# A change to a kernel

A Trainium2 kernel in Tile. Each change is traced through the code before it is run; then its result is given, and at the end why.

## The inputs

From the reference program:

~~~python
D_MODEL = 1024
BATCH = 1
SEQ = 512
DEPTH = 2
CTX_LEN = 256
GRID_W = 64
HEAD_DIM = 64
ROPE_THETA = 10000.0
QBLK = 128
EPS = 1e-6
A_HEADS = (D_MODEL // 2) // HEAD_DIM
A_KV_HEADS = A_HEADS // 4
A_WIDTH = A_HEADS * HEAD_DIM
B_WIDTH = D_MODEL - A_WIDTH
CONV_WIDTH = 31
AB_IN = A_WIDTH + 2 * A_KV_HEADS * HEAD_DIM + 2 * B_WIDTH
C_HEADS = (D_MODEL // 2) // HEAD_DIM
C_KV_HEADS = C_HEADS // 4
C_WIDTH = C_HEADS * HEAD_DIM
WINDOW = 128
D_WIDTH = D_MODEL - C_WIDTH
POOL_SIZES = (2, 4, 8, 16)
POOL_GROUP_WIDTH = D_WIDTH // len(POOL_SIZES)
CD_IN = C_WIDTH + 2 * C_KV_HEADS * HEAD_DIM + D_WIDTH
N_EXPERT_GROUPS = 4
EXPERTS_PER_GROUP = 8
N_EXPERTS = N_EXPERT_GROUPS * EXPERTS_PER_GROUP
TOP_K_INNER = 2
D_EXPERT = D_MODEL // 2
MOE_BLOCK = 128
kernel_name = 'hybrid_dit_gqa_conformer_swa_pool_hmoe'
~~~

The reference program's inputs, by name, type and shape:

~~~text
x: float32 [1, 512, 1024]
c: float32 [1, 1024]
ctx: float32 [1, 256, 1024]
c_ctx: float32 [1024]
mod_w: float32 [2, 1024, 6144]
mod_b: float32 [2, 6144]
ln1_g: float32 [2, 1024]
ln2_g: float32 [2, 1024]
w_in_ab: float32 [1, 1024, 1792]
w_out_ab: float32 [1, 1024, 1024]
q_norm_a: float32 [1, 64]
k_norm_a: float32 [1, 64]
conv_w: float32 [1, 31, 512]
conv_b: float32 [1, 512]
conv_ln_g: float32 [1, 512]
conv_ln_b: float32 [1, 512]
w_in_cd: float32 [1, 1024, 1280]
w_out_cd: float32 [1, 1024, 1024]
q_norm_c: float32 [1, 64]
k_norm_c: float32 [1, 64]
sink_c: float32 [1, 8]
pool_w: float32 [1, 4, 128, 128]
pool_scale: float32 [1, 512]
rt_grp_w: float32 [2, 1024, 4]
rt_grp_b: float32 [2, 4]
rt_exp_w: float32 [2, 1024, 32]
rt_exp_b: float32 [2, 32]
ex_gate: float32 [2, 32, 1024, 512]
ex_up: float32 [2, 32, 1024, 512]
ex_down: float32 [2, 32, 512, 1024]
~~~

## The kernel

This version passes the check below. Parts that the changes do not touch are left out, as marked.

~~~python
from contextlib import ExitStack
import concourse.bass as bass
import concourse.tile as tile
from concourse import mybir
from concourse._compat import with_exitstack
F32 = mybir.dt.float32
F32R = mybir.dt.float32r
BF = mybir.dt.bfloat16
I32 = mybir.dt.int32
AF = mybir.ActivationFunctionType
OP = mybir.AluOpType
AX = mybir.AxisListType
# ... lines 13 to 16 left out
D = 1024
KT = D // 128
# ... lines 19 to 23 left out
NE, NG, EPG, FE = 32, 4, 8, 512
# ... lines 25 to 48 left out
def hybrid_dit_kernel(ctx: ExitStack, tc: tile.TileContext, a, out, dbg=None):
# ... lines 50 to 54 left out
    keep = ctx.enter_context(tc.tile_pool(name="keep", bufs=1))
# ... lines 56 to 67 left out
        def add(self, pool, name, n):
            self.free += [(pool, f"{name}{i}") for i in range(n)]
# ... lines 70 to 89 left out
    def X(t):
        return Xs[t]
    def x_tiles(*ts):
        if 0 in ts:
            xa = keep.tile([128, XT, D], F32, tag="X0", name="X0", bufs=1)
            Xs.update((t, xa[:, t, :]) for t in range(XT))
        for t in range(XT, TT):
            if t in ts:
                Xs[t] = keep.tile([128, D], F32, tag=f"X{t}", name=f"X{t}", bufs=1)
# ... lines 99 to 124 left out
    def tok(t):
        return slice(t * 128, (t + 1) * 128)
    def gemv(l, ch, w):
        ps = sm("mps")
# ... lines 129 to 134 left out
        rows = keep.tile([128, 512], F32, tag="mrows", name="mrows", bufs=1)
        nc.vector.tensor_copy(rows, ps)
        def finish():
            pt = sm("mpt")
            for b in range(4):
                nc.tensor.matmul(pt[:, 2 * b:2 * b + 2], rows[:, b * 128:(b + 1) * 128], C("s2"), start=True, stop=True)
# ... lines 141 to 149 left out
    rowD = [{n: dram.tile([2, D], F32, name=f"row{n}{l}") for n in ("g1", "A2", "B2", "g2")} for l in range(2)]
    def mod_rows(l, name, src):
        ps = sm("gps")
# ... lines 153 to 159 left out
        ps = sm("bps")
# ... lines 161 to 166 left out
    def row_bcast(l, name, r, dst):
        nc.sync.dma_start(dst, rowD[l][name][r:r + 1, :].to_broadcast([128, D]))
# ... lines 169 to 178 left out
    def rstd_of(work, src, junk):
        return rpow(work, square_sum(work, src, junk), 1, 1.0 / D)
    class Split:
# ... lines 182 to 187 left out
        def high(self, t):
            hi = pages.new("wh", F32R)
            nc.scalar.activation(hi, t, AF.Copy)
# ... lines 191 to 220 left out
    def qk_norm(l, t, ps, withq, v, work, room=None, fill=lambda n: None):
# ... lines 222 to 234 left out
        nc.scalar.activation(v[:, t, :], ps[:, 640:768], AF.Copy)
        ss = work.tile([128, 10], F32, tag="qss", name="qss", bufs=2)
        nc.vector.tensor_reduce(ss[:, :nh], t1[:, :nh, :], AX.X, OP.add)
# ... lines 238 to 241 left out
    def qk_rotate(l, t, n0, qn, W, mid):
# ... lines 243 to 262 left out
        if withq:
            nc.scalar.activation(qs[:, :, 0, :].bitcast(F32R), qn[:, 0:8, :], AF.Copy)
        nc.scalar.activation(ks[:, :, 0:2, :].bitcast(F32R), kn, AF.Copy)
# ... lines 266 to 269 left out
    def qk_trans(t, parts, QS, KS):
        qs, ks = parts
        pq = []
        if qs is not None:
            for g in range(2):
# ... lines 275 to 277 left out
                nc.scalar.activation(QS(t)[:, 4 * g:4 * g + 4, :], ps.rearrange("p (j n) -> p j n", j=4), AF.Copy)
# ... lines 279 to 282 left out
    class Attention:
        def __init__(self, l, work, units, QS, KS, v, oT, extra, between=lambda i: None):
# ... lines 285 to 287 left out
            for i in range(n + 2):
# ... lines 289 to 317 left out
                if q:
                    nc.scalar.activation(self.out(q["j"], q["t"]), q["o"][:, 0:128], AF.Copy)
# ... lines 320 to 324 left out
        def scores(self, u):
# ... lines 326 to 334 left out
            u["span"] = slice(k0, 768)
# ... lines 336 to 349 left out
        def maxi(self, u, h):
            nm = u["nm"][:, h:h + 1]
            nc.vector.tensor_reduce(nm, u["S"][h][:, u["span"]], AX.X, OP.max, negate=True)
# ... lines 353 to 380 left out
        def evac(self, u, g):
            if g < len(u["tp"]):
                ps, c0, n = u["tp"][g]
                dst, src = u["pT"][:, c0:c0 + n, :], ps[:, :n * 128].rearrange("p (c n) -> p c n", n=128)
                nc.scalar.activation(dst, src, AF.Copy)
# ... lines 386 to 392 left out
    hD = [dram.tile([NTK, D], F32, name=f"hD{l}") for l in range(2)]
    yD = [dram.tile([NTK * 4, 512], F32, name=f"yD{l}") for l in range(2)]
    A2s = [None, None]
    class OutProj:
        def __init__(self, l, work, tiles, wo, feat, pre_a, pre_b, after_products, router, more):
# ... lines 398 to 401 left out
            for r in range(1 - l, -1, -1):
                for name in ("g1", "A2", "B2")[:3 - 2 * l]:
                    b = self.b[name, r] = pages.new(name) if r else work.tile([128, D], F32, name=f"{name}b")
# ... lines 405 to 450 left out
        def parts(self, t):
# ... lines 452 to 455 left out
            for src in self.feat(t):
                n = src.shape[1]
                nc.scalar.activation(fh[:, o:o + n, :], src, AF.Copy)
# ... lines 459 to 465 left out
                        nc.tensor.matmul(s["ps"][:, h * 512:(h + 1) * 512], f[x][:, k, :], self.wo[h](p, k, 0, 512),
                                         start=(k == 0 and c == 0), stop=(k == KT - 1 and c == 2))
            if k1 == KT:
                pages.done([f[1]])
        def chain_a(self, t, s):
            work, r = self.work, 0 if t < XT else 1
            tmp = s["tmp"] = work.tile([128, D], F32, tag="otmp", name="otmp", bufs=1)
            for h in range(2):
                c = slice(h * 512, (h + 1) * 512)
                nc.vector.tensor_tensor(tmp[:, c], s["ps"][:, c], self.b["g1", r][:, c], OP.mult)
                nc.vector.tensor_tensor(X(t)[:, c], X(t)[:, c], tmp[:, c], OP.add)
        def chain_b(self, t, s):
            r = 0 if t < XT else 1
            hT = s["hT"] = self.work.tile([128, KT, 128], F32, tag="h2T", name="h2T", bufs=1)
            for h in range(2):
                tp = sm("h2p")
                for i in range(4):
                    k = h * 4 + i
                    nc.tensor.transpose(tp[:, i * 128:(i + 1) * 128], X(t)[:, k * 128:(k + 1) * 128], ident)
                for i in range(4):
# ... lines 486 to 489 left out
                    else:
                        nc.scalar.activation(hT[:, k, :], src, AF.Copy, scale=g)
            s["rs"] = rstd_of(self.work, X(t), s["tmp"])
# ... lines 493 to 498 left out
        def rows_a(self, t, s, eng):
            s["x2"] = self.work.tile([128, D], F32, tag="x2", name="x2", bufs=1)
            if self.l == 0:
                eng.tensor_tensor(s["x2"], X(t), self.b["A2", 0 if t < XT else 1], OP.mult)
        def rows_b(self, t, s):
# ... lines 504 to 506 left out
            else:
                nc.scalar.activation(x2, X(t), AF.Copy, scale=s["rs"][:, 0:1])
# ... lines 509 to 518 left out
    def proj(ps, h, tk, w, o, n, ks=range(KT)):
        for k in ks:
            for c, (x, p) in enumerate(((0, 0), (0, 1), (1, 0))):
                nc.tensor.matmul(ps[:, o:o + n], h(x, k, tk), w(p, k, 0, n), start=(k == 0 and c == 0),
# ... lines 523 to 550 left out
    class Conv:
# ... lines 552 to 554 left out
        def add(self, ct):
            acc, glu, w = self.acc[:, ct, :], self.glu, lambda i: convp[:, ct, i:i + 1]
            def first():
                self.started.add(ct)
                nc.vector.tensor_scalar(acc, glu[:, ct, 0:CW], w(0), w(TAPS), op0=OP.mult, op1=OP.add)
            def tap(i):
                nc.vector.scalar_tensor_tensor(acc, glu[:, ct, i:i + CW], w(i), acc, OP.mult, OP.add)
            def ptap(i):
                if i == TAPS - PTAPS:
                    if ct >= 2:
                        self.merge(ct - 2)
                    self.part[ct] = self.work.tile([128, CW], F32, tag="part", name="part", bufs=2)
                    nc.scalar.activation(self.part[ct], glu[:, ct, i:i + CW], AF.Copy, scale=w(i))
                else:
                    t = self.work.tile([128, CW], F32, tag="prod", name="prod", bufs=2)
                    nc.scalar.activation(t, glu[:, ct, i:i + CW], AF.Copy, scale=w(i))
                    nc.gpsimd.tensor_tensor(self.part[ct], self.part[ct], t, OP.add)
            self.v += [first] + [lambda i=i: tap(i) for i in range(1, TAPS - PTAPS)]
            self.p += [lambda i=i: ptap(i) for i in range(TAPS - PTAPS, TAPS)]
# ... lines 574 to 586 left out
    def products_done(wo, feats, then):
# ... lines 588 to 590 left out
        then()
    def mixer_ab(more, after_products):
        with pool_of("m0") as m0:
            pages.add(m0, "M", 4)
            acc = m0.tile([128, 4 * CW], F32, name="acc")
            xn = [pages.new("xn") for _ in range(3)] + [acc[:, i * D:(i + 1) * D] for i in range(3)]
# ... lines 597 to 618 left out
            with pool_of("m0r", "right") as mr, pool_of("m0h") as mh:
# ... lines 620 to 625 left out
                with pool_of("m0b") as work:
                    def last(i):
# ... lines 628 to 631 left out
                    wo = mixer_ab_att(work, lambda t: hi[:, :, tok(t)], KS, v, oT, conv, last_q, last)
# ... lines 633 to 639 left out
        for t in range(TT):
            dump(f"X0{t}", X(t))
        return slot
    def mixer_ab_in(work, xn, hi, v, glu, conv):
        la = keep.tile([128, 5, NTK], F32R, tag="X0", name="la", bufs=1)
        lows = [la[:, k, :] for k in range(5)]
        lows += [keep.tile([128, NTK], F32R, tag=f"X{t}", name=f"l{t}", bufs=1) for t in range(XT, TT)]
        def h(x, k, tk):
            return lows[k][:, tk] if x else hi[:, k, tk]
# ... lines 649 to 686 left out
        def mm_u(ct, b, ps, w, ks):
            col = (2 * (ct % 2) + b) * 128
            for k in ks:
                for c, (p, x) in enumerate(((0, 0), (0, 1), (1, 0))):
                    for o, n in ((0, NX), (NX, NC)):
                        nc.tensor.matmul(ps[:, o:o + n], w(p, k, col, 128), h(x, k, slice(o, o + n)),
# ... lines 693 to 792 left out
        def last(i):
            qk_trans(seq[i], Q[i], lambda t: hi[:, :, tok(t)], la)
            pages.done(rooms[i])
        return [lambda i=i: last(i) for i in (4, 5)], la
    mods = []
    def mixer_ab_att(work, QS, KS, v, oT, conv, last_q, last):
# ... lines 799 to 805 left out
        def rows():
# ... lines 807 to 811 left out
        def extra(i):
# ... lines 813 to 820 left out
            if i % 2 == 0 and n < len(jobs):
# ... lines 822 to 824 left out
                if n == 4:
                    fin.append(rows)
# ... lines 827 to 842 left out
            if len(units) - 2 <= i <= len(units):
                last(i - len(units) + 2)
# ... lines 845 to 863 left out
    class Router:
# ... lines 865 to 876 left out
        def select(self, t):
            T, LG = self.temp, self.LG[:, t, :]
            gl, el = LG[:, 0:4], LG[:, 4:36].rearrange("p (g e) -> p g e", g=NG)
            gm, sc, g2, pen, em = T(1, "gm"), T(4, "sc"), T(1, "g2"), T(4, "pen"), T(NE, "em")
            nc.vector.tensor_reduce(gm, gl, AX.X, OP.max)
            nc.vector.scalar_tensor_tensor(sc, gl, gm, C("r4"), OP.is_ge, OP.mult)
            nc.vector.tensor_reduce(g2, sc, AX.X, OP.max)
            nc.vector.tensor_scalar(pen, sc, g2, NEG, op0=OP.is_lt, op1=OP.mult)
            nc.vector.tensor_tensor(em.rearrange("p (g e) -> p g e", g=NG), el, pen[:, :, None].to_broadcast([128, NG, EPG]), OP.add)
            for k in range(2):
                m, sc2, b, o = self.m[:, k, t:t + 1], T(NE, "sc2"), T(1, "b"), self.O[:, 2 * t + k, :]
                nc.vector.tensor_reduce(m, em, AX.X, OP.max)
                nc.vector.scalar_tensor_tensor(sc2, em, m, C("r32"), OP.is_equal, OP.mult)
                nc.vector.tensor_reduce(b, sc2, AX.X, OP.max)
# ... lines 891 to 899 left out
        def ranks(self, t):
# ... lines 901 to 909 left out
            nc.vector.tensor_reduce(rank, rk, AX.X, OP.add)
# ... lines 911 to 930 left out
        def finish(self):
            val, T = self.val, self.temp
            tk, row = (T(2 * NE, n).rearrange("p (b e) -> p b e", b=2) for n in ("tk", "row"))
            nc.vector.scalar_tensor_tensor(tk, val[:, :, 1, :], 128.0, val[:, :, 0, :], OP.mult, OP.add)
            for q in range(2):
                src = tk[q * 64:(q + 1) * 64].rearrange("p b (g q i) -> p b g q i", g=2, q=2)[:, :, :, q, :]
# ... lines 937 to 945 left out
            nc.vector.scalar_tensor_tensor(sidx, tk, 4.0, row, OP.mult, OP.add)
        def weights(self, work):
            nt, gl = self.nt, self.LG[:, :, 0:4]
            T = lambda shape, name: work.tile([128] + shape, F32, name=name)
            gm, gd, gs, d, ex = T([nt], "wgm"), T([nt, 4], "wgd"), T([nt], "wgs"), T([nt], "wd"), T([nt], "wex")
            nc.vector.tensor_reduce(gm, gl, AX.X, OP.max)
# ... lines 952 to 955 left out
            nc.vector.tensor_reduce(gs, gd, AX.X, OP.add)
# ... lines 957 to 959 left out
        def slots(self, pool, work):
            nt, val = self.nt, self.val
            self.iota = pool.tile([128, nt * 128], F32, name="iotaf")
            it = work.tile([128, nt * 128], I32, tag="ys", name="iotai", bufs=1)
            nc.gpsimd.iota(it, pattern=[[1, nt * 128]], base=0, channel_multiplier=0)
            nc.gpsimd.tensor_copy(self.iota, it)
            self.tokp = pool.tile([128, 2, NE // 2], F32, name="tokp")
            nc.vector.tensor_copy(self.tokp, gidx)
# ... lines 968 to 979 left out
            self.ws = pool.tile([128, 2, NE], F32, name="ws")
            nc.vector.tensor_copy(self.ws, ps[:, :2 * NE].rearrange("p (b e) -> p b e", b=2))
    order = [g * EPG + i for i in range(EPG) for g in range(NG)]
    def when(count, engines, body):
        c = nc.values_load(count, engines=engines, min_val=0, max_val=2 * NTK,
                           skip_runtime_bounds_check_because="a count of at most two assignments a token")
        with tc.If(c > BLK):
            body()
    def moe(run, tail):
        l, nt = run.l, run.nt
        with pool_of(f"moe{l}") as pool:
            pages.add(pool, "S", NS[l])
            run.pools.append(pool)
            r = run.route
            run.ahead(FIRST[1])
            run.buffers(pool)
            dump(f"LG{l}", r.LG.rearrange("p t n -> p (t n)"))
            dump(f"cnt{l}", cnti)
            with pool_of(f"moew{l}") as run.wp:
                run.main()
            tail()
            pages.drop(pool)
    class Experts:
        def __init__(self, l, nt, pools):
            self.l, self.nt, self.ntok, self.g2b, self.pools = l, nt, nt * 128, [], pools
            self.W, self.stores = {}, []
            self.queue = [(0, 0), (0, 1)]
            for n in range(1, NE):
                self.queue += [(n, 0), (n, 1)] + [(n - 1, 2)] * (n > 1) + [(0, 2)] * (n == 1)
            self.queue = [(n, i, p) for n, i in self.queue + [(NE - 1, 2)] for p in range(4)]
        def router(self, work):
            self.route.work = work
            return self.route
        def ahead(self, most=None, spare=0, queue=nc.sync):
            while self.queue and most != 0 and len(pages.free) > spare and any(p[0] in self.pools for p in pages.free):
                n, i, p = self.queue.pop(0)
                t = pages.new("w", pools=self.pools)
                self.W.setdefault((n, i), []).append(t)
                queue.dma_start(t, a["ex"][self.l, order[n], i, p])
                most = most and most - 1
        def used(self, *chunks):
            for c in chunks:
                pages.done(self.W.pop(c))
            self.ahead()
        def buffers(self, pool):
            self.pool = pool
            self.gu = big("gu")[:, :].rearrange("p (b n) -> p b n", b=2)
            self.yy = big("yy")[:, :].rearrange("p (b n) -> p b n", b=2)
            self.Xg = [[pool.tile([128, D], F32, name=f"Xg{b}{i}") for i in range(n)] for b, n in ((0, 3), (1, 1))]
            for t in self.Xg[0] + self.Xg[1]:
                nc.scalar.activation(t, zeros.to_broadcast([128, D]), AF.Copy)
            for ps in (self.gu, self.yy):
                nc.scalar.activation(ps.rearrange("p b n -> p (b n)"), zeros.to_broadcast([128, D]), AF.Copy)
        def gather(self, dst, idx):
            nc.gpsimd.indirect_dma_start(out=dst[:, :], out_offset=None, in_=hD[self.l][:self.ntok, :],
                                         in_offset=bass.IndirectOffsetOnAxis(ap=idx, axis=0),
                                         bounds_check=self.ntok - 1, oob_is_err=False)
        def scatter(self, b, idx):
            ys = self.wp.tile([128, 512], F32, tag=f"ys{b}", name=f"ys{b}", bufs=(3, 1)[b])
            nc.scalar.activation(ys, self.yy[:, b, :], AF.Copy)
            return lambda: self.store(ys, idx)
        def store(self, ys, idx):
            st = nc.gpsimd.indirect_dma_start(out=yD[self.l][:4 * self.ntok, :],
                                              out_offset=bass.IndirectOffsetOnAxis(ap=idx, axis=0),
                                              in_=ys[:, :], in_offset=None, bounds_check=4 * self.ntok - 1, oob_is_err=False)
            for s in self.stores:
                tc.declare_no_dep(st.ins, s, reason="rows of other assignments")
            self.stores.append(st.ins)
        def scaled(self, dst, b, w, c):
            rows = slice(c * 64, (c + 1) * 64)
            nc.vector.scalar_tensor_tensor(dst, self.yy[rows, b, :], w[rows], self.g2b[0][rows, c * 512:(c + 1) * 512], OP.mult, OP.mult)
        def add(self, t, c, ps):
            x = X(t)[:, c * 512:(c + 1) * 512]
            nc.vector.tensor_tensor(x, x, ps, OP.add)
        def result(self, n):
            e, rows = order[n], slice(n % 2 * 64, (n % 2 + 1) * 64)
            ys = self.wp.tile([128, D], F32, tag="ys", name="ys", bufs=1)
            for c in range(2):
                self.scaled(ys[rows, c * 512:(c + 1) * 512], 0, self.route.ws[:, 0, e:e + 1], c)
            return ys
# ... lines 1060 to 1066 stand in the diff
        def onehot(self, tk):
            oh = self.wp.tile([128, self.ntok], F32R, tag="oh", name="oh", bufs=1)
            nc.vector.tensor_scalar(oh, self.route.iota, tk, None, op0=OP.is_equal)
            return oh
# ... lines 1071 to 1083 stand in the diff
            oh = self.onehot(tk)
            for c in range(2):
                self.scaled(ys[c * 64:(c + 1) * 64], b, w, c)
            nc.scalar.activation(hi, ys, AF.Copy)
            nc.gpsimd.tensor_tensor(lo, ys, hi.bitcast(F32), OP.subtract)
            for t in range(self.nt):
                for c in range(2):
                    rows = slice(c * 64, (c + 1) * 64)
                    ps = sm("cmb")
                    for i, y in enumerate((hi, lo)):
                        nc.tensor.matmul(ps, oh[rows, tok(t)], y[rows], start=(i == 0), stop=(i == 1))
                    self.add(t, c, ps)
        def transposed(self, src, b, n):
            xt = self.wp.tile([128, KT, 128], F32, tag=f"xt{b}", name=f"xt{b}", bufs=n)
            for h in range(2):
                ps = sm("xtp")
                for k in range(4):
                    nc.tensor.transpose(ps[:, k * 128:(k + 1) * 128], src[:, (h * 4 + k) * 128:(h * 4 + k + 1) * 128], ident)
                if self.l == 1:
                    modulate_T(1, 0, h, ps, xt)
                    continue
                dst = xt[:, h * 4:h * 4 + 4, :]
                ps = ps.rearrange("p (k n) -> p k n", k=4)
                if h:
                    nc.vector.tensor_copy(dst, ps)
                else:
                    nc.scalar.activation(dst, ps, AF.Copy)
            return xt
        def mm_gate_up(self, b, xt, q, w):
            for k in range(KT):
                for c in range(2):
                    nc.tensor.matmul(self.gu[c * 64:(c + 1) * 64, b, :], xt[:, k, q * 64:(q + 1) * 64],
                                     w[k][:, c * 512:(c + 1) * 512], start=(k == 0), stop=(k == KT - 1))
        def hidden(self, nb, tag="hh"):
            sg = self.wp.tile([128, 2, 256], F32, tag="sg", name="sg", bufs=1)
            hh = self.wp.tile([128, 2, 256], F32, tag=tag, name="hh", bufs=1)
            nc.scalar.activation(sg[:, :nb], self.gu[:, :nb, 0:256], AF.Silu)
            nc.vector.tensor_tensor(hh[:, :nb], sg[:, :nb], self.gu[:, :nb, 256:512], OP.mult)
            return hh
        def hidden_T(self, hh, nb):
            ps = sm("htp")
            for b in range(nb):
                for c in range(2):
                    nc.tensor.transpose(ps[:, (2 * b + c) * 128:(2 * b + c + 1) * 128], hh[:, b, c * 128:(c + 1) * 128], ident)
            t = self.wp.tile([128, 2, 2, 2, 64], F32, tag="ht", name="ht", bufs=1 + self.l)
            nc.vector.tensor_copy(t[:, :nb].rearrange("p b c g n -> p (b c g n)"), ps[:, :nb * 256])
            return t
        def mm_down(self, b, t, w):
            for f in range(4):
                for c in range(2):
                    nc.tensor.matmul(self.yy[c * 64:(c + 1) * 64, b, :], t[:, b, f % 2, f // 2, :],
                                     w[f][:, c * 512:(c + 1) * 512], start=(f == 0), stop=(f == 3))
        def main(self):
            W, Xg = self.W, self.Xg
            xT, hT = {}, {}
            NP = NE // 2
            def pair_col(t, m):
                c = (m % 2) * 8 + m // 2
                return t[:, c:c + 1]
            def gather0(m):
                self.gather(Xg[0][m % 3], pair_col(gidx[:, 0], m))
            def gather1(m):
                c = (m % 2) * 8 + m // 2
                when(cntp[0:1, c:c + 1], [POOL], lambda: self.gather(Xg[1][0], pair_col(gidx[:, 1], m)))
            def trans(m, b):
                xT[m, b] = self.transposed(Xg[b][m % 3 if b == 0 else 0], b, 2 - b)
            def down(n, then=lambda: None):
                t, e, r = hT.pop(n), order[n], self.route
                self.mm_down(0, t, W[n, 2])
                then()
                if self.l == 0:
                    when(cnti[0:1, e:e + 1], [PE], lambda: self.mm_down(1, t, W[n, 2]))
                    self.used((n, 2))
                    self.scatter(0, sidx[:, 0, e:e + 1])()
# ... lines 1158 to 1172 stand in the diff
            gather0(2)
            self.ahead(queue=nc.gpsimd)
            self.route.weights(self.wp)
            over = self.overflow(self.pool, self.route.cnt)
            if self.l == 1:
                self.route.slots(self.pool, self.wp)
            trans(0, 0)
            trans(0, 1)
            gather1(1)
            for n in range(NE):
# ... lines 1183 to 1188 stand in the diff
                self.used((n, 0), (n, 1))
                if self.l == 0 and n >= NE - 2:
                    self.gates()
                hh = self.hidden(2)
                if n % 2 and m + 1 < NP:
                    trans(m + 1, 0)
                    trans(m + 1, 1)
                    if m + 3 < NP:
                        gather0(m + 3)
                    if m + 2 < NP:
                        gather1(m + 2)
                def turn():
                    hT[n] = self.hidden_T(hh, 2)
                if n:
                    down(n - 1, turn if self.l else lambda: None)
                if n == NE - 1 and self.l == 0:
# ... lines 1205 to 1218 stand in the diff
                row_bcast(self.l, "g2", len(self.g2b), t)
                self.g2b.append(t)
        def overflow(self, rp, cnt):
            nlev = (self.ntok - 2 * BLK) // BLK
            over = rp.tile([128, NE, nlev], F32, name="over")
            nc.vector.tensor_tensor(over, cnt[:, :, None].to_broadcast([128, NE, nlev]),
                                    C("lev")[:, None, :nlev].to_broadcast([128, NE, nlev]), OP.is_gt)
            self.nblk = rp.tile([128, NE], F32, name="nblk")
            nc.vector.tensor_reduce(self.nblk, over, AX.X, OP.add)
            tot = rp.tile([128, 1], F32, name="tot")
            nc.vector.tensor_reduce(tot, self.nblk, AX.X, OP.add)
            toti = rp.tile([128, 1], I32, name="toti")
            nc.vector.tensor_copy(toti, tot)
            return toti
        def rest(self, rp, toti, O, rank, nt):
            l, ns, nblk, Xr = self.l, 2 * nt, self.nblk, self.Xg[0][0]
            W = [pages.new("w") for _ in range(12)]
            nrest = nc.values_load(toti[0:1, 0:1], min_val=0, max_val=MAXOVF,
                                   skip_runtime_bounds_check_because="24 blocks of 64 hold all the assignments")
            with tc.If(nrest > 0):
                cum = [rp.tile([128, NE], F32, name=f"cum{i}") for i in range(2)]
                nc.vector.tensor_copy(cum[0], nblk)
                cur = 0
                for step in (1, 2, 4, 8, 16):
                    nc.vector.tensor_copy(cum[1 - cur][:, :step], cum[cur][:, :step])
                    nc.vector.tensor_tensor(cum[1 - cur][:, step:], cum[cur][:, step:], cum[cur][:, :NE - step], OP.add)
                    cur = 1 - cur
                inc = cum[cur]
                exc = cum[1 - cur]
                nc.vector.tensor_tensor(exc, inc, nblk, OP.subtract)
                spare = dict(tag="ys0", bufs=3) if l == 0 else dict(tag="ys", bufs=1)
                cmp = rp.tile([128, MAXOVF, NE], BF, name="cmp", **spare)
                nc.vector.tensor_tensor(cmp, inc[:, None, :].to_broadcast([128, MAXOVF, NE]),
                                        C("blk")[:, :, None].to_broadcast([128, MAXOVF, NE]), OP.is_le)
                bexp = rp.tile([128, MAXOVF], F32, name="bexp")
                nc.vector.tensor_reduce(bexp, cmp, AX.X, OP.add)
                nc.vector.tensor_scalar(bexp, bexp, float(NE - 1), None, op0=OP.min)
                bexpi = rp.tile([128, MAXOVF], I32, name="bexpi")
                nc.vector.tensor_copy(bexpi, bexp)
                ob = rp.tile([128, ns, NE], F32, name="ob", **spare)
                nc.vector.tensor_tensor(ob, O, exc[:, None, :].to_broadcast([128, ns, NE]), OP.mult)
                slot = rp.tile([128, ns], F32, name="slot")
                nc.vector.tensor_reduce(slot, ob, AX.X, OP.add)
                nc.vector.scalar_tensor_tensor(slot, slot, float(BLK), rank, OP.mult, OP.add)
                low = rp.tile([128, ns], F32, name="low")
                nc.vector.tensor_scalar(low, rank, float(2 * BLK), BIG, op0=OP.is_lt, op1=OP.mult)
                sloti = rp.tile([128, ns], I32, name="sloti")
                nc.vector.scalar_tensor_tensor(sloti, slot, -float(2 * BLK), low, OP.add, OP.add)
                rows = rp.tile([128, ns], I32, name="rows")
                nc.gpsimd.iota(rows, pattern=[[512, nt], [2, 2]], base=0, channel_multiplier=4)
                fill = rp.tile([128, MAXOVF * BLK // 128], I32, name="fill")
                nc.vector.memset(fill, int(BIG))
                nc.gpsimd.dma_start(ovf[l].rearrange("(p n) o -> p (n o)", p=128), fill)
                if l == 1:
                    nc.gpsimd.dma_start(wD.rearrange("(t p k) o -> p t (k o)", p=128, k=2), wt[:, :nt, :])
                for s in range(ns):
                    nc.gpsimd.indirect_dma_start(out=ovf[l][:, :],
                                                 out_offset=bass.IndirectOffsetOnAxis(ap=sloti[:, s:s + 1], axis=0),
                                                 in_=rows[:, s:s + 1], in_offset=None,
                                                 bounds_check=MAXOVF * BLK - 1, oob_is_err=False)
                with tc.For_i(0, nrest, 1) as i:
                    e = nc.values_load(bexpi[0:1, bass.ds(i, 1)], engines=SP_ONLY, min_val=0, max_val=NE - 1,
                                       skip_runtime_bounds_check_because="clamped above")
                    for c in range(12):
                        nc.sync.dma_start(W[c], a["ex"][l, bass.ds(e, 1), c // 4, c % 4].rearrange("o p n -> (o p) n"))
                    r = rp.tile([128, 1], I32, name="r")
                    for h in range(2):
                        nc.sync.dma_start(r[h * 64:(h + 1) * 64, :], ovf[l][bass.ds(i * BLK, BLK), :])
                    rf = rp.tile([128, 3], F32, name="rf")
                    nc.vector.tensor_copy(rf[:, 0:1], r)
                    ri = rp.tile([128, 2], I32, name="ri")
                    nc.vector.tensor_tensor(ri[:, 0:1], rf[:, 0:1], C("half"), OP.add)
                    nc.vector.tensor_scalar(ri[:, 1:2], r, 2, None, op0=OP.arith_shift_right)
                    nc.gpsimd.indirect_dma_start(out=Xr[:, :], out_offset=None, in_=hD[l][:self.ntok, :],
                                                 in_offset=bass.IndirectOffsetOnAxis(ap=ri[:, 1:2], axis=0),
                                                 bounds_check=self.ntok - 1, oob_is_err=False)
                    xt = self.transposed(Xr, 0, 2)
                    self.mm_gate_up(0, xt, 0, W[0:8])
                    t = self.hidden_T(self.hidden(1, ("hhr", "hh")[l]), 1)
                    self.mm_down(0, t, W[8:12])
                    if l == 1:
# ... lines 1300 to 1302 left out
                        nc.gpsimd.indirect_dma_start(out=rf[:, 2:3], out_offset=None, in_=wD[:, :],
                                                     in_offset=bass.IndirectOffsetOnAxis(ap=ri[:, 0:1], axis=0),
                                                     bounds_check=2 * self.ntok - 1, oob_is_err=False)
# ... lines 1306 to 1309 left out
        def rest_store(self, rp, ri):
            ys = rp.tile([128, 512], F32, tag="ys1", name="ysr", bufs=1)
            nc.scalar.activation(ys, self.yy[:, 0, :], AF.Copy)
            nc.gpsimd.indirect_dma_start(out=yD[self.l][:4 * self.ntok, :],
                                         out_offset=bass.IndirectOffsetOnAxis(ap=ri[:, 0:1], axis=0),
                                         in_=ys[:, :], in_offset=None, bounds_check=4 * self.ntok - 1,
# ... lines 1316 to 1322 left out
    def combine(t, y, g2b, eng=nc.vector):
        nc.scalar.activation(y[0], y[0], AF.Copy, scale=wt[:, t, 0:1])
        nc.vector.scalar_tensor_tensor(y[0], y[1], wt[:, t, 1:2], y[0], OP.mult, OP.add)
        eng.tensor_tensor(y[0], y[0], g2b[0 if t < XT else 1], OP.mult)
        nc.vector.tensor_tensor(X(t), X(t), y[0], OP.add)
    PAD = 8
    def mixer_cd(g2b, more, after_products):
        with pool_of("m1") as m1:
# ... lines 1331 to 1338 left out
            with pool_of("m1k") as mk:
                KS = mk.tile([128, 4, NTK], F32R, name="KS1")
                us = mk.tile([128, 4, NX + 2 * PAD], F32, name="us")
                with pool_of("m1a") as work:
                    pages.add(work, "E", 9)
                    last = mixer_cd_in(m1, mk, g2b, QS, KS, v, us)
                    pages.drop(work)
                with pool_of("m1b") as work:
                    wo = mixer_cd_att(work, QS, KS, v, us, oT, uT, last)
# ... lines 1348 to 1355 left out
    def mixer_cd_in(m1, mk, g2b, QS, KS, v, us):
# ... lines 1357 to 1363 left out
        def rows(t, eng=nc.vector, then=lambda: None):
            y = Y[t]
            combine(t, y, g2b, eng)
            then()
            ss = square_sum(mk, X(t), y[1])
            def normed():
                rs = rpow(mk, ss, 1, 1.0 / D)
                nc.vector.tensor_scalar(y[0], X(t), rs[:, 0:1], None, op0=OP.mult)
                if t >= XT:
                    pages.free.append((keep, f"X{t}"))
# ... lines 1374 to 1376 left out
        def trans(t):
# ... lines 1378 to 1389 left out
            for g in range(2):
# ... lines 1391 to 1397 left out
                ks = slice(4 * g, 4 * g + 4)
# ... lines 1399 to 1402 left out
        def u_trans(t):
# ... lines 1404 to 1406 left out
            nc.scalar.activation(us[:, :, PAD + t * 128:PAD + (t + 1) * 128], ps.rearrange("p (g n) -> p g n", g=4), AF.Copy)
# ... lines 1408 to 1410 left out
        def h(t):
            return lambda x, k, tk: Y[t][x][:, k, :]
# ... lines 1413 to 1431 left out
        rows(seq[0], then=lambda: highs(wq, slice(0, 2)))()
        highs(wq, slice(2, 4))
        lows(wq)
        trans(seq[0])
        rows(seq[1])()
        for i, t in enumerate(seq):
            P[t] = big("qps")
            qkv(t, i)
            if i == 0:
                highs(wu, slice(0, 4))
# ... lines 1442 to 1454 left out
            def fill(n):
                if i + 2 < TT:
                    nxt.append(rows(seq[i + 2], nc.vector))
# ... lines 1458 to 1464 left out
            if t < XT:
                U[t] = mk.tile([128, 512], F32, tag="ut", name="ut", bufs=2)
                nc.scalar.activation(U[t], pu, AF.Copy)
# ... lines 1468 to 1472 left out
        def last():
            qk_trans(seq[-1], Q[seq[-1]], QS, KS)
            u_trans(seq[-1])
        return rotate, last
# ... lines 1477 to 1495 left out
    def mixer_cd_att(work, QS, KS, v, us, oT, uT, last):
# ... lines 1497 to 1503 left out
        def rows():
# ... lines 1505 to 1507 left out
        def extra(i):
# ... lines 1509 to 1511 left out
            if i == 1:
                last[0]()
            if i == 2:
                last[1]()
# ... lines 1516 to 1519 left out
            if 0 <= n < len(jobs):
# ... lines 1521 to 1525 left out
                if n == 6:
                    fin.append(rows)
# ... lines 1528 to 1537 left out
        def pool(g):
            mean = pool_sum(work, g, us, POOLS[g])
            def mix(q):
# ... lines 1541 to 1544 left out
                nc.scalar.activation(uT[g // 2][:, g % 2, :], py, AF.Copy, scale=plsc[:, g:g + 1])
# ... lines 1546 to 1563 left out
    def extra_slot(l):
        gp = right[0].enter_context(pool_of(f"route{l}", "right"))
        p = right[1].enter_context(pool_of(f"x4{l}", "right"))
        pages.add(p, "T", NT[l])
        nt = TT if l == 0 else XT
        run = Experts(l, nt, [keep, p])
        run.route = Router(l, nt, gp)
# ... lines 1571 to 1625 left out
def layouts(i):
    import numpy as np
    i = {k: np.asarray(v) for k, v in i.items()}
    def rows(w, n=D):
# ... lines 1630 to 1645 left out
    mw = rows(i["mod_w"])
# ... lines 1647 to 1651 left out
    ug = np.stack([u.reshape(D, 4, 128), g.reshape(D, 4, 128)], 2).reshape(D, 2, 512)
    w4 = np.zeros((4, 4, 128, PAGE), wa.dtype)
    w4[0:3] = paged(rows(np.stack([ug[:, 0], ug[:, 1], q])))
    w4[3, :2] = paged(rows(kv))
# ... lines 1656 to 1658 left out
    w3[0, :2] = paged(rows(wc[:, 512:768]))
    w3[1] = paged(rows(pairs(wc[:, :512])))
    w3[2] = paged(rows(wc[:, 768:]))
    o["w_in_cd"] = w3
    wo = np.stack([i["w_out_ab"][0], i["w_out_cd"][0]])
    att = wo[:, :512].reshape(2, 2, 4, 64, D).transpose(0, 2, 1, 3, 4).reshape(2, 512, D)
    wo = rows(np.concatenate([att, wo[:, 512:]], 1))
# ... lines 1666 to 1673 left out
    rt = rows(np.concatenate([i["rt_grp_w"], i["rt_exp_w"]], 2))
    o["rt_w"] = rt.transpose(1, 0, 2, 3).reshape(128, -1)
    gt = rows(i["ex_gate"]).reshape(2, NE, 128, KT, 2, 256)
    up = rows(i["ex_up"]).reshape(2, NE, 128, KT, 2, 256)
# ... lines 1678 to 1682 left out
    ex[:, :, 2] = paged(rows(i["ex_down"]))
    o["ex"] = ex
    return {k: np.ascontiguousarray(v) for k, v in o.items()}
def kernel(**inputs):
# ... lines 1687 to 1696 left out
    out = nc.dram_tensor("out_0_dram", (NX, D), _mybir.dt.float32, kind="ExternalOutput").ap()
# ... lines 1698 to 1700 left out
    return r.results[0]["out_0_dram"].reshape(1, NX, D)
~~~

## The check

Each version is built for the chip and then run in the instruction-level simulator with its race detector on. The run must end, and the outputs must be finite and agree with the reference within bounds. A version can fail by a data race, a semaphore race, a deadlock, NaN or inf, wrong values, a read of memory that it has not written, or a refusal by the build. The simulator fills memory that was never written with NaN and refuses most reads of bytes that still belong to an earlier tile. Tile gives a tile its slot at its first write; tiles of one tag take their slots in the order in which the code first writes them, while other ready work may be reordered; a deadlock over slots is found when the kernel is built. The race detector takes semaphore waits and drains, with what follows from them, as order. Queue order serves between TensorE's matmuls and transposes, except in the row-tile case below; on another engine it does not order a compute instruction's write after an earlier compute instruction's read, whatever the distance. It also counts as data races, when nothing orders them, two engines on one PSUM bank and 32-partition quadrant, reads included; two matmuls from different row tiles of one tiling mode into one bank and quadrant; and two Pool instructions in which different Q7 cores both read or both write the same 16 partitions, the cores being counted from each operand's start partition. A wait on an engine's compute instruction covers its earlier compute instructions. Most reads of SBUF or PSUM bytes last written under another tensor's name are refused, padding included.

## Change 1, to the kernel above

~~~diff
--- before.py
+++ after.py
@@ -1060,7 +1060,7 @@
         def parts(self, n, ys):
             if n % 2 == 0:
                 self.hi, self.lo = (self.wp.tile([128, D], F32R, tag=nm, name=nm, bufs=1) for nm in ("hi", "lo"))
-            rows, last = slice(n % 2 * 64, (n % 2 + 1) * 64), n == NE - 1
+            rows, last = slice(n % 2 * 64, (n % 2 + 1) * 64), n >= NE - 3
             for c in (slice(0, 512), slice(512, D)) if last else (slice(0, D),):
                 nc.scalar.activation(self.hi[rows, c], ys[rows, c], AF.Copy)
                 (nc.vector if last else nc.gpsimd).tensor_tensor(self.lo[rows, c], ys[rows, c], self.hi[rows, c].bitcast(F32), OP.subtract)
@@ -1071,13 +1071,20 @@
         def pair_onehot(self, m):
             c = (m % 2) * 8 + m // 2
             return self.onehot(self.route.tokp[:, 0, c:c + 1])
-        def combine(self, oh):
+        def combine(self, oh, then=None):
             for c in range(2):
                 for t in range(self.nt):
                     ps = sm("cmb")
                     for i, y in enumerate((self.hi, self.lo)):
                         nc.tensor.matmul(ps, oh[:, tok(t)], y[:, c * 512:(c + 1) * 512], start=(i == 0), stop=(i == 1))
-                    self.add(t, c, ps)
+                    if then and t % 3 == 1:
+                        x, y = X(t)[:, c * 512:(c + 1) * 512], self.wp.tile([128, D], F32, tag="ys", name="ys", bufs=1)[:, 0:512]
+                        nc.scalar.activation(y, ps, AF.Copy)
+                        nc.gpsimd.tensor_tensor(x, x, y, OP.add)
+                    else:
+                        self.add(t, c, ps)
+                    if then:
+                        then(t, c)
         def block(self, b, w, tk):
             hi, lo = (self.wp.tile([128, 512], F32R, tag=nm, name=nm, bufs=1) for nm in ("bhi", "blo"))
             ys = self.wp.tile([128, D], F32, tag="ys", name="ys", bufs=1)[:, 0:512]
@@ -1158,15 +1165,19 @@
                     st = self.scatter(1, sidx[:, 1, e:e + 1])
                     when(cnti[0:1, e:e + 1], [POOL], st)
                     return
+                early = n % 2 == 0 and 0 < n < NE - 2
+                if early or n == NE - 1:
+                    oh = self.pair_onehot(n // 2 - early)
                 ys = self.result(n)
-                if n % 2 == 0 and n > 0:
-                    self.combine(self.pair_onehot(n // 2 - 1))
+                if early:
+                    self.combine(oh)
                 self.parts(n, ys)
                 def second():
                     self.mm_down(1, t, W[n, 2])
                     self.block(1, r.ws[:, 1, e:e + 1], r.tok[:, 1, e:e + 1])
                 when(cnti[0:1, e:e + 1], COMPUTE, second)
                 self.used((n, 2))
+                return oh if n == NE - 1 else None
             gather0(0)
             gather1(0)
             gather0(1)
@@ -1183,6 +1194,7 @@
                 m, e = n // 2, order[n]
                 w = W[n, 0] + W[n, 1]
                 if n == NE - 1 and self.l == 1:
+                    self.combine(self.pair_onehot(m - 1))
                     self.rest(self.wp, over, self.route.O, self.route.rank, self.nt)
                 self.mm_gate_up(0, xT[m, 0], n % 2, w)
                 when(cnti[0:1, e:e + 1], [PE], lambda: self.mm_gate_up(1, xT[m, 1], n % 2, w))
@@ -1205,14 +1217,14 @@
                     self.rest(self.wp, over, self.route.O, self.route.rank, self.nt)
                 if n == 0 or self.l == 0:
                     turn()
-            down(NE - 1)
+            oh = down(NE - 1)
             if self.l == 0:
                 self.gates()
                 return
-            self.combine(self.pair_onehot(NP - 1))
-            for c in range(2):
-                for t in range(self.nt):
-                    nc.scalar.dma_start(out[t * 128:(t + 1) * 128, c * 512:(c + 1) * 512], X(t)[:, c * 512:(c + 1) * 512])
+            def store(t, c):
+                c = slice(c * 512, (c + 1) * 512)
+                nc.sync.dma_start(out[t * 128:(t + 1) * 128, c], X(t)[:, c])
+            self.combine(oh, store)
         def gates(self):
             while len(self.g2b) < 1 + (self.nt > XT) and any(p[0] is keep for p in pages.free):
                 t = pages.new("g2b", pools=[keep])
~~~

### Trace

1. The diff, hunk by hunk.
- `parts`: `last` becomes `n >= NE - 3`, so n = 29, 30, 31. For these the `lo` subtract moves from Pool to Vector and is done in two column halves; tiles `hi`, `lo`, `ys`.
- `combine`: gains `then`. For `t % 3 == 1` it evacuates PSUM `cmb` through ScalarE into a new `ys` tile and adds on Pool. `then(t, c)` is called after each add.
- `down`: `early` is n = 2, 4, ..., 28. The one-hot (tag `oh`, `bufs=1`) is made before `result(n)`. For n = 31 a one-hot of pair 15 is made early as well, kept and returned.
- `main`: at n = 31 in layer 1, pair 14 is combined before `rest`.
- Tail: `oh = down(NE - 1)`, then `self.combine(oh, store)`; the stores of `out` move from the ACT queue into `store` on SP.

2. `parts`. Are the Vector operands legal at n = 29? `rows` is 64:128, and `lo`, `ys` and `hi` all start at partition 64, so both SBUF inputs start in one quadrant. At n = 30 `rows` is 0:64 and all of them start at 0. `hi` is written by ScalarE from the same half before Vector reads it through `bitcast(F32)`. Cross-engine order is a tracked dependency, so this hunk is sound.

3. Pair accounting. The main loop at turn n calls `down(n - 1, ...)`. `down(2)` has early true and combines pair 2//2 - 1 = 0; `down(16)` combines pair 7; `down(28)` combines pair 13. `down(30)` has n < 30 false, so it combines nothing. At the top of turn 31, m = 15 and `self.combine(self.pair_onehot(m - 1))` takes pair 14. By then `down(29)` has run, so parts 28 and 29 of `hi` and `lo` are filled. `down(30)` comes later in that turn and takes new `hi` and `lo`. Pair 15 is left for the tail. Every pair 0 to 15 is therefore counted once, and no value goes missing here.

4. Does `combine` at the top of turn 31 clash with `rest`? It makes `oh` for pair 14 and reads it in 2 × 4 × 2 = 16 matmuls, all traced before `rest`. Nothing reads that tile afterwards. Its slot can come free for whatever `rest` does; lines 1306 to 1309 are left out.

5. The early one-hot at n = 2 to 28: `oh = self.pair_onehot(...)`, then `result(n)`, then `self.combine(oh)`, then `parts`, then `when(..., second)`. The last read of `oh` is in `combine`, before `second`. Inside `second`, `block` calls `oh = self.onehot(tk)`, the next tile of tag `oh`. The earlier one's readers are all traced ahead of it, so a single slot serves. `ys` from `result(n)` is not displaced, since `combine(oh)` without `then` allocates no `ys`.

6. The same at n = 31, layer 1. The guard `if early or n == NE - 1` makes `oh` = `self.pair_onehot(15)`: `tensor_scalar` writes tile A of tag `oh`, shape [128, 512] for nt = 4, with `name="oh", bufs=1`. Next come `result(31)` and `parts(31)`. `early` is false, so `combine` is not called. Then `when(cnti[0:1, e:e + 1], COMPUTE, second)` traces `second`, whatever the count is at run time, because `body()` sits under `tc.If`.

7. Inside that `second`: `self.mm_down(1, ...)`, then `self.block(1, ...)`, whose line `oh = self.onehot(tk)` writes tile B of tag `oh` in the same `self.wp`. Tile B needs the only slot. Who still needs tile A? `return oh if n == NE - 1 else None` hands A to the tail, and `self.combine(oh, store)` reads it in `nc.tensor.matmul(ps, oh[:, tok(t)], y[...])`, 16 matmuls traced after the If. A's release hangs on all its accessors, these included.

8. Could those 16 matmuls be scheduled ahead of the If, freeing A for B? Their inputs A, `hi` and `lo` are ready before it. Their outputs are `sm("cmb")` tiles, and `block` also takes `sm("cmb")` tiles, one per (t, c): eight of them inside the If. The definition of `sm` is left out. If it shares one tag, as its single pool of small banks in the calls suggests, the first-write order of a tag puts the block's eight before the tail's. Even without that, the tail's PSUM tiles must be emptied by adds on X: `self.add(0, 0, ps)` reads and writes `X(0)[:, 0:512]`, which `block` also updates. Traced later, that add is ordered after the block's add into those bytes.

9. Step 8 can be tightened on the adds. The tail needs eight `cmb` tiles of one 2 KiB bank each, which is all 8 banks of PSUM, while the slots for `big("gu")` and `big("yy")`, two [128, 2, 512] fp32 tiles, take 2 × 2 banks = 4. At most 4 banks are left, so at most four of the eight tail tiles can be filled before an add on X frees one. That add waits for the block's add, the block's add waits for the block's matmuls, and these read tile B. Tile B waits for A's release, which waits for the fifth and later tail matmuls. The cycle closes without the definition of `sm`. Moreover the block's own matmuls would need banks.

10. Does another pool or tag break the cycle? `onehot` hard-codes `self.wp`, `tag="oh"`, `bufs=1`; `pair_onehot` and `block` both go through it. In the old code the tail evaluated `self.pair_onehot(NP - 1)` after `down(NE - 1)`, so B came first and was dead by then. The moved line removes that order.

11. Remaining places. In the tail, `t % 3 == 1` holds for t = 1 only, once per c. `y` is a fresh `ys`, written by ScalarE from PSUM and read by Pool from SBUF, so Pool touches no PSUM. The name `y` is rebound after the `for i, y` loop has finished, so no wrong operand results. `store(t, c)` reads X(t) columns after the add in trace order, and the SP DMA depends on it. In layer 0 `down` returns before the new lines, so `oh` is None and `gates` returns before use.

12. Weighing. The values, operands and stores hold up. The one fault is the slot of tag `oh` in `down(31)` of layer 1: tile A is live across the If in which tile B must take its place. It depends on no run-time count or schedule, and the slot allocation at build time should meet it before any simulation. The forecast is a deadlock over slots.

Verdict before the run: it deadlocks (chance of passing: 4 in 100).

### Result

The version deadlocked.

~~~text
DeadlockException: Deadlock detected!
Tile oh_17331 (needed by I-17319, BassTileConditionalBlock from kernel.py::986) is waiting for a slot of tag 'oh' (without tag= or offset=, a tile's tag is its name) of pool 'moew1' (bufs=1); all of that tag's slots are held by oh_17304.
If the tiles on a line above must be live at the same time, raise bufs= for their tag or give some of them another tag.
  line 1710, in kernel: with _tile.TileContext(nc) as tc:
~~~

## Trying a fix

Steps 6 and 7 found this: `oh_17304`, holding the one slot of tag `oh` in `moew1`, is tile A; `oh_17331`, needed by conditional block `I-17319`, is tile B. The repair must first write A after the block; doing so needs no second buffer.

~~~diff
--- before.py
+++ after.py
@@ -1167,6 +1167,6 @@
                     return
                 early = n % 2 == 0 and 0 < n < NE - 2
-                if early or n == NE - 1:
-                    oh = self.pair_onehot(n // 2 - early)
+                if early:
+                    oh = self.pair_onehot(n // 2 - 1)
                 ys = self.result(n)
                 if early:
@@ -1178,5 +1178,5 @@
                 when(cnti[0:1, e:e + 1], COMPUTE, second)
                 self.used((n, 2))
-                return oh if n == NE - 1 else None
+                return self.pair_onehot(n // 2) if n == NE - 1 else None
             gather0(0)
             gather1(0)
~~~

The last block's one-hot is now written and read before pair 15's tile, whose readers in the tail need nothing later of tag `oh`. The early one-hots for n = 2 to 28 stay, as do the split adds and the stores. No buffer is added, so the space total is unchanged. The remaining risk is a fault that the build never reached, in the `ys` tiles of the tail, the Pool adds or the SP stores; steps 2 and 11 found none. Chance of passing: 90 in 100.

The patched version passed the check.

The run confirms that the build now orders the program and that the whole check passes; the patched version was not run on a chip. The patch cures the fault with no added buffer. It gives up the early one-hot of pair 15, while those for n = 2 to 28 stay. "The repair must first write A after the block" is too strong: a second buffer or another free tag would also separate the tiles, if the space holds it. No hunk was tested alone.

## Why change 1 failed

The rule, from the message and Tile's slot scheme, is that one tag's `bufs` must cover the tiles live together. `onehot` gives every one-hot the tag `oh` with `bufs=1`. Before the change the tail called `self.pair_onehot(NP - 1)` only after `down(NE - 1)`, when the block's tile was dead.

On a chip. The build stops while the instructions are being ordered, so no program exists and nothing reaches a chip.

The trace in hindsight. Steps 6 and 7 decided it.

Step 1 is false in "For these the `lo` subtract moves": n = 31 was already on Vector under `n == NE - 1`; only 29 and 30 move.

Step 9 is false in "before an add on X frees one": for t = 1 `nc.scalar.activation(y, ps, AF.Copy)` releases the bank, for two of the eight tiles. Step 8 makes the same slip in "must be emptied by adds on X". The cycle still stands, as that `ys` tile follows the block's `ys` in the same one-slot tag. Step 9 also miscounts in "the fifth and later tail matmuls": each `cmb` tile takes two matmuls, so four filled tiles hold eight, and those held back are the ninth and later.

Steps 8 and 9 rested on left-out lines: `sm`, `big` and the size of each PSUM tile. The message settles their doubt whether the tail could run first. The patched version bears out step 11 on the tail's adds and stores as far as the check goes.

To carry over. When the first write of a pool tile is hoisted above other code, conditional or not, while its reads stay below, list every tile of the same tag first written in between, through helpers too, and compare the number that must be live together with `bufs`.
